# A change to a kernel

A Trainium2 kernel in Tile. Each change is traced through the code before it is run; then its result is given, and at the end why.

## The inputs

From the reference program:

~~~python
D_MODEL = 1024
BATCH = 1
SEQ = 512
DEPTH = 1
N_HEADS_RWKV = 8
HEAD_RWKV = 64
RWKV_WIDTH = N_HEADS_RWKV * HEAD_RWKV
LORA_W = 64
LORA_A = 64
LORA_G = 128
RWKV_GN_EPS = 64e-5
N_HEADS_NSA = 8
N_KV_GROUPS = 2
HEADS_PER_GROUP = N_HEADS_NSA // N_KV_GROUPS
HEAD_NSA = 64
NSA_Q_WIDTH = N_HEADS_NSA * HEAD_NSA
NSA_KV_WIDTH = N_KV_GROUPS * HEAD_NSA
CMP_BLOCK = 32
CMP_STRIDE = 16
CMP_HIDDEN = 128
SEL_BLOCK = 64
N_SELECT = 16
WINDOW = 512
Q_BLOCK = 128
N_BAND = WINDOW // Q_BLOCK + 1
NEG_INF = -1e30
FORCED_SCORE = 1e4
NUM_BUCKETS = 32
MAX_DISTANCE = 1024
N_GROUPS = 4
EXPERTS_PER_GROUP = 8
N_EXPERTS = N_GROUPS * EXPERTS_PER_GROUP
TOP_K_INNER = 2
D_EXPERT = 512
MOE_BLOCK = 128
ALPHA = (2 * DEPTH) ** 0.25
BETA = (8 * DEPTH) ** -0.25
LN_EPS = 1e-5
SHIFT_SPLITS = (RWKV_WIDTH, RWKV_WIDTH, RWKV_WIDTH, LORA_W, LORA_A, LORA_G)
SHIFT_WIDTH = 3 * RWKV_WIDTH + LORA_W + LORA_A + LORA_G
kernel_name = 'hybrid_rwkv7_nsa_hmoe_deepnorm'
~~~

The reference program's inputs, by name, type and shape:

~~~text
x: float32 [1, 512, 1024]
rel_bias: float32 [32, 8]
w_in: float32 [1, 1024, 5144]
shift_mu: float32 [1, 1792]
rw_w0: float32 [1, 512]
rw_w2: float32 [1, 64, 512]
rw_a0: float32 [1, 512]
rw_a2: float32 [1, 64, 512]
rw_g2: float32 [1, 128, 512]
rw_kk: float32 [1, 512]
rw_ka: float32 [1, 512]
rw_rk: float32 [1, 8, 64]
rw_ln_g: float32 [1, 512]
rw_ln_b: float32 [1, 512]
cmp_pe_k: float32 [1, 32, 64]
cmp_w1_k: float32 [1, 2048, 128]
cmp_w2_k: float32 [1, 128, 64]
cmp_pe_v: float32 [1, 32, 64]
cmp_w1_v: float32 [1, 2048, 128]
cmp_w2_v: float32 [1, 128, 64]
w_up_rwkv: float32 [1, 512, 1024]
w_up_nsa: float32 [1, 512, 1024]
w_out: float32 [1, 1024, 1024]
ln1_g: float32 [1, 1024]
ln1_b: float32 [1, 1024]
router_group_w: float32 [1, 1024, 4]
router_group_b: float32 [1, 4]
router_expert_w: float32 [1, 1024, 32]
router_expert_b: float32 [1, 32]
exp_w1: float32 [1, 32, 1024, 512]
exp_w3: float32 [1, 32, 1024, 512]
exp_w2: float32 [1, 32, 512, 1024]
ln2_g: float32 [1, 1024]
ln2_b: float32 [1, 1024]
~~~

## The kernel

This version passes the check below. Parts that the changes do not touch are left out, as marked.

~~~python
import math
from contextlib import ExitStack, nullcontext
import numpy as np
import concourse.bass as bass
import concourse.tile as tile
from concourse import mybir
from concourse._compat import with_exitstack
F32 = mybir.dt.float32
F32R = mybir.dt.float32r
BF16 = mybir.dt.bfloat16
I32 = mybir.dt.int32
AF = mybir.ActivationFunctionType
ALU = mybir.AluOpType
AX = mybir.AxisListType
PSUM = bass.MemoryType.PSUM
DRAM = bass.MemoryType.DRAM
S = 512
D = 1024
NT = S // 128
KD = D // 128
CH = 64
NCH = S // CH
DECAY_C = math.exp(-0.5)
NEG = -1e30
ALPHA = 2.0 ** 0.25
LN_EPS = 1e-5
GN_EPS = 64e-5
T2, T4, T2N = 9, 7, 7
LAT = 2.5
QLAT = 9.0
HOP = 0.8
NZ = 5
LAG = 1.3
NWARM, EARLY, WOFF, FINE = 2, 7, 2, 9
PAIRS, PQ, LF0, LASTF, SC = 11, 2, 2, 1, 2
LASTC, HALFAT = 256, 6
T5_STARTS = [16, 21, 27, 35, 46, 59, 77, 99, 128, 166, 216, 280, 363, 470, 609]
def _const_layout():
    lay, off = {}, 0
    for n, w in (("ident", 128), ("iota64", 64), ("rev32", 32), ("slot", 4), ("tok", 4), ("ones64", 128), ("ones2", 2), ("ma", 64),
                 ("mr", 64), ("lvl", 2 * 64), ("m16", 64), ("eye16", 256), ("rowm", 4), ("t5", 640), ("tri", 128)):
        lay[n] = (off, w)
        off += w
    return lay, off
CL, CW = _const_layout()
CM, CF = CL["ones64"][0], CL["t5"][0]
def _consts():
    c = np.zeros((128, CW), np.float32)
    def put(n, a):
        o, w = CL[n]
        c[:a.shape[0], o:o + w] = a
# ... lines 52 to 80 left out
    def __init__(self, nc, outs):
        self.nc, self.outs = nc, outs or {}
    def __call__(self, name, dst_fn, src):
        if name in self.outs:
            self.nc.sync.dma_start(dst_fn(self.outs[name]), src)
class PEQueue:
    def __init__(self, nc):
        self.e, self.us = nc.tensor, 0.0
    def matmul(self, out, lhsT, rhs, **kw):
        n = 1
        for s in rhs.shape[1:]:
            n *= s
        self.us += max(n, 256) / 2400 if rhs.dtype == F32R else max(4 * n, 128) / 2400
        return self.e.matmul(out, lhsT, rhs, **kw)
    def transpose(self, out, in_, idn):
        self.us += 0.11
        return self.e.transpose(out, in_, idn)
def run_streams(gens, pe):
    END = object()
# ... lines 100 to 103 left out
    while gens:
        c = [g for g in gens if g not in stuck and ready[g] <= clock]
        if not c:
            c = [g for g in gens if g not in stuck]
            assert c, "streams wait for each other"
            clock = min(ready[g] for g in c)
# ... lines 110 to 123 left out
def trunk_kernel(ctx, tc, I, cst, out, dbg_outs=None, stop=None):
# ... lines 125 to 129 left out
    constm = ctx.enter_context(tc.tile_pool(name="constm", bufs=1))
    csm = constm.tile([128, CM], F32, name="csm")
    nc.scalar.dma_start(csm[:, 0:128], cst[:, 0:128])
    keep = ctx.enter_context(tc.tile_pool(name="keep", bufs=1))
    frs = ctx.enter_context(ExitStack())
    wp = ctx.enter_context(tc.tile_pool(name="wp", bufs=1))
    ws = wp.tile([128, 4, 1024], F32, name="ws", tag="wu")
    wps = ctx.enter_context(ExitStack())
    wq = wps.enter_context(tc.tile_pool(name="wq", bufs=1))
    mix = ctx.enter_context(ExitStack())
    const = mix.enter_context(tc.tile_pool(name="const", bufs=1))
    csf = const.tile([128, CF - CM], F32, name="csf")
    def C(n):
        o, w = CL[n]
        return csm[:, o:o + w] if o < CM else csf[:, o - CM:o - CM + w]
    ident = C("ident")
    epsln = constm.tile([128, 2], F32, name="epsln")
    nc.gpsimd.memset(epsln[:, 0:1], LN_EPS)
    nc.gpsimd.memset(epsln[:, 1:2], GN_EPS)
    scr = ctx.enter_context(tc.tile_pool(name="dram", bufs=1, space=DRAM))
    yT = keep.tile([128, 2, 4, S], F32, name="yT", tag="k0")
    yrT, ynT = yT[:, 0], yT[:, 1]
    pst = ctx.enter_context(ExitStack())
    ps = pst.enter_context(tc.tile_pool(name="ps", bufs=1, space=PSUM))
    def bank(tag="w"):
        return ps.tile([128, 512], F32, name="ps_" + tag, tag=tag, bufs={"w": 3, "a": 2}.get(tag, 1))
    def bank_a():
        return bank("a")
    rw = mix.enter_context(tc.tile_pool(name="rw", bufs=1))
    nst = ctx.enter_context(ExitStack())
    ns = nst.enter_context(tc.tile_pool(name="ns", bufs=1))
    xh = keep.tile([128, KD, S], F32R, name="xh", tag="k1")
    xl = keep.tile([128, KD, S], F32R, name="xl", tag="k2")
    xin = []
    for t in range(NT):
        xt = rw.tile([128, D], F32, name="xin", tag="t4", bufs=T4)
        nc.sync.dma_start(xt, x2[t * 128:(t + 1) * 128])
        xin.append(xt)
    prow = const.tile([42, 128], F32, name="prow")
    PR = {}
# ... lines 170 to 178 left out
    prm = const.tile([128, 42], F32, name="prm")
    omm = const.tile([128, 14], F32, name="omm")
    def pr(n, j):
        return prm[:, PR[n] + j:PR[n] + j + 1]
    loads = []
    def load_split(pieces, raw3=None, eng=None, hi_eng=nc.scalar.copy):
        raw = wq.tile([128, 1024], F32, name="wraw", tag="wraw", bufs=2)
        loads.append(0)
        n = (len(loads) + WOFF) % 3
        hi, lo = (ws[:, 2 * n + m].bitcast(F32R) if n < 2 else wq.tile([128, 1024], F32R, name="w%d" % m, tag="w%d" % m) for m in range(2))
        for dst, src in pieces:
            nc.sync.dma_start(dst(raw), src)
        w = raw3 or 1024
        hi_eng(hi[:, :w], raw[:, :w])
        (eng or nc.gpsimd).tensor_sub(lo[:, :w], raw[:, :w], hi[:, :w].bitcast(F32))
        return hi, lo
    def kview(t, w):
        return t[:, :KD * w].rearrange("p (k c) -> p k c", k=KD)
    def zload(c0, w=128, **engs):
        return load_split([(lambda t: kview(t, w), w_in[:, c0:c0 + w].rearrange("(k p) c -> p k c", p=128))], KD * w, **engs)
    warm = rw.tile([128, 1], F32, name="warm")
# ... lines 200 to 205 left out
    for k in range(KD):
        if not k:
            first.append(zload(1536, eng=nc.vector, hi_eng=nc.vector.tensor_copy))
        nc.scalar.copy(xh[:, k, :], xps[k])
# ... lines 210 to 213 left out
    lora = const.tile([128, 512], F32, name="lora")
    nc.sync.dma_start(lora[0:64], I["rw_w2"][0])
    nc.sync.dma_start(lora[64:128], I["rw_a2"][0])
    g2 = const.tile([128, 512], F32, name="g2")
    nc.sync.dma_start(g2, I["rw_g2"][0])
    def parameters():
        p = bank()
        pe.transpose(p[:, 0:42], prow, ident[:42, :42])
        nc.scalar.copy(prm, p[:, 0:42])
        nc.gpsimd.tensor_scalar(omm, prm[:, 0:14], -1.0, 1.0, op0=ALU.mult, op1=ALU.add)
    def mm3(p, ah, al, bh, bl, kd=KD, apart=False):
        n = 0
        pairs = (ah, bh), (al, bh), (ah, bl)
        steps = [[(k, q)] for q in pairs for k in range(kd)] if apart else [[(k, q) for q in pairs] for k in range(kd)]
        for step in steps:
            for k, (a, b) in step:
                pe.matmul(p, a(k), b(k), start=n == 0, stop=n == 3 * kd - 1)
                n += 1
            yield 0.0
    def drain(g):
        for _ in g:
            pass
    done = set()
    zt = {}
    def zblock(key, guard, c0, post, w=128, load=None, late=None):
        def run(wt):
            hi, lo = kview(wt[0], w), kview(wt[1], w)
            p = bank()
            yield from mm3(p[:w], lambda k: hi[:, k, :], lambda k: lo[:, k, :], lambda k: xh[:, k, :], lambda k: xl[:, k, :],
                           apart=key == ("wa",))
            if late:
                yield from need(late)
            if key == ("wa",):
                parameters()
            post(p)
        return key, guard, load or (lambda: zload(c0, w)), run
    def shifted(p, blk, z):
        nc.scalar.activation(z, p, AF.Copy, scale=omm[:, blk:blk + 1])
        nc.vector.scalar_tensor_tensor(z[:, 1:], p[:, :S - 1], prm[:, blk:blk + 1], z[:, 1:],
                                       op0=ALU.mult, op1=ALU.add)
        return z
# ... lines 255 to 267 left out
    def need(*keys):
        while not set(keys) <= done:
            yield None
    def T2t(name):
        return rw.tile([128, S], F32, name=name, tag="t2", bufs=T2)
    def T4t(name, *shape):
        return rw.tile([128] + list(shape), F32, name=name, tag="t4", bufs=T4)
    def c3(t):
        return t.rearrange("p (c t) -> p c t", t=CH)
    def c4(t):
        return t.rearrange("p (m e t) -> p m e t", e=2, t=CH)
    def parts(c):
        b = 64 * (c % 2)
        return slice(b, b + 64), slice(64 - b, 128 - b)
    HS = (slice(0, 64), slice(64, 128))
    zwa = rw.tile([128, S], F32, name="zwa")
    sgl = rw.tile([128, S], F32, name="sgl")
    sts = [rw.tile([128, 128], F32, name="st%d" % i) for i in range(2)]
    for t in sts:
        nc.gpsimd.memset(t, 0.0)
    vpad = rw.tile([128, CH + S], F32, name="vpad")
    nc.gpsimd.memset(vpad[:, 0:CH], 0.0)
    PC = rw.tile([128, 2, NCH], F32, name="PC")
    one = rw.tile([128, CH], F32, name="one")
    nc.gpsimd.memset(one, 1.0)
    def post_wa(p):
        shifted(p, 12, zwa)
        nc.scalar.activation(zwa[0:64], zwa[0:64], AF.Tanh)
    def post_g(p):
        shifted(p, 13, sgl)
        nc.scalar.activation(sgl, sgl, AF.Sigmoid)
    def post_rkv(n, blk):
        def f(p):
            zt[n] = shifted(p, blk, vpad[:, CH:] if n == "v" else rw.tile([128, S], F32, name="z" + n, tag="z" + n, bufs=1))
        return f
# ... lines 303 to 311 left out
    def rwkv_a(j, R):
# ... lines 313 to 329 left out
        P = rw.tile([128, NCH, CH + 1], F32, name="P", tag="P", bufs=1)
# ... lines 331 to 339 left out
        rn = rw.tile([128, 8], F32, name="rn", tag="rn", bufs=1)
# ... lines 341 to 353 left out
        AR = T4t("AR", 4, 4, CH)
# ... lines 355 to 360 left out
        k2 = T2t("k2")
        nc.vector.tensor_scalar(k2, a, -1.0, pr("ka", j), op0=ALU.add, op1=ALU.mult)
        nc.vector.scalar_tensor_tensor(k2, k2, 1.0, k, op0=ALU.add, op1=ALU.mult)
        bb = T2t("bb")
        nc.gpsimd.tensor_mul(bb, kkn, a)
        BK = T4t("BK", 4, 4, CH)
# ... lines 367 to 374 left out
        QA = rw.tile([128, 2, NCH, CH], F32, name="QA", tag="QA", bufs=1)
        QR = T4t("QR", 2, NCH, CH)
# ... lines 377 to 392 left out
        d16 = rw.tile([128, 8, 16], F32, name="d16", tag="d16", bufs=1)
        nc.vector.tensor_reduce(d16, dg.rearrange("p q (k c) -> p q c k", c=16), axis=AX.X, op=ALU.add)
        s1 = scr.tile([8, 128, 16], F32, name="s1", tag="s1", bufs=2)
        nc.sync.dma_start(s1.rearrange("q p c -> p q c"), d16)
        Dm = rw.tile([64, 16, 16], F32, name="Dm", tag="d1k", bufs=1)
        nc.sync.dma_start(Dm.rearrange("p r c -> p (r c)"), s1.rearrange("q (a r) c -> (q a) (r c)", r=16))
        X = rw.tile([64, 2, 16, 16], F32, name="X16", tag="X16", bufs=1)
        nc.gpsimd.tensor_copy(X[:, 0], C("eye16")[0:64].rearrange("p (r c) -> p r c", c=16))
        tm = rw.tile([64, 16, 16], F32, name="tm16", tag="tm16", bufs=1)
# ... lines 402 to 411 left out
        BN = BKc
# ... lines 413 to 423 left out
        s2 = scr.tile([2, 64, 256], F32, name="s2", tag="s2", bufs=2)
        nc.sync.dma_start(s2.rearrange("w p x -> p w x"), X.rearrange("p w r c -> p w (r c)"))
        X2c = rw.tile([128, 16, 16], F32, name="x2c", tag="d1k", bufs=1)
        nc.sync.dma_start(X2c, s2.rearrange("w (q a) (r c) -> (a r) (w q) c", a=8, c=16))
        T = T2t("T").rearrange("p (q t) -> p q t", t=CH)
        TT = T2t("TT").rearrange("p (q t) -> p q t", t=CH)
# ... lines 430 to 437 left out
        UV = T4t("UV", NCH, 128)
        LV = T2t("LV").rearrange("p (m h t) -> p m h t", h=2, t=CH)
# ... lines 440 to 461 left out
        def lm(i):
            return C("lvl")[:, None, 64 * i:64 * i + 64].to_broadcast([128, 8, CH])
        def b8(p):
            return p.rearrange("p (q t) -> p q t", t=CH)
        Z = T2t("Z").rearrange("p (q t) -> p q t", t=CH)
# ... lines 467 to 487 left out
    def rwkv_b(j, R):
# ... lines 489 to 492 left out
        for c in range(NCH):
# ... lines 494 to 496 left out
            if c:
                pe.matmul(rp[:, 0:128], ARc[:, c, :], st, start=True, stop=True)
                rh = rw.tile([128, 2, CH], F32, name="rh", tag="rh", bufs=2)
# ... lines 500 to 509 left out
            if c < NCH - 1:
# ... lines 511 to 521 left out
                if c < NCH - 2:
                    sP = rw.tile([128, 128], F32, name="sP", tag="sP", bufs=2)
# ... lines 524 to 530 left out
        mu = rw.tile([128, 8], F32, name="gnm", tag="gnm", bufs=2)
# ... lines 532 to 537 left out
        va = rw.tile([128, 8], F32, name="gnv", tag="gnm", bufs=2)
# ... lines 539 to 558 left out
    rrow_d = scr.tile([8, 640], F32, name="rrow_d")
    rrep_d = [scr.tile([128, 2, 640], F32, name="rrep%d" % j) for j in range(4)]
    def t2n(name, *shape):
        return ns.tile([128] + list(shape), F32, name=name, tag="t2n", bufs=T2N)
    def repeat(j):
        nc.sync.dma_start(rrep_d[j], rrow_d[j::4][None].to_broadcast([128, 2, 640]))
    def strip(j):
        t = ns.tile([128, 2, S], F32, name="strip", tag="strip", bufs=2)
        r = rrep_d[j]
        nc.sync.dma_start(t, bass.AP(tensor=r.tensor, offset=r.offset + 127, ap=[[1279, 128], [640, 2], [1, S]]))
        return t
    def split2(p, name, dup, scale=1.0, W=S):
        lo = ns.tile([128, W], F32R, name=name + "l", tag=name + "l", bufs=1)
        st = [ns.tile([128, W], F32R, name=name + "h%d" % g, tag=name + "h%d" % g, bufs=1) for g in range(2)]
        for g in range(2):
            nc.scalar.activation(st[g][HS[g]], p[HS[g]], AF.Copy, scale=scale)
            nc.vector.scalar_tensor_tensor(lo[HS[g]], p[HS[g]], scale, st[g][HS[g]].bitcast(F32),
                                           op0=ALU.mult, op1=ALU.subtract)
        for g in range(2):
            nc.gpsimd.dma_start(st[g][HS[1 - g]], st[g][HS[g]] if dup else lo[HS[g]])
        return st, lo
    def post_copy(key, tag, rows, w, func=AF.Copy):
        def f(p):
            zt[key] = ns.tile([128, w], F32, name="zn", tag=tag, bufs=1)
            nc.scalar.activation(zt[key][:rows], p[:rows], func)
        return f
    def post_zc(n, tag):
        def f(p):
            zt["zc" + n] = ns.tile([128, 2, 256], F32, name="zc", tag=tag, bufs=1)
            nc.scalar.copy(zt["zc" + n], p.rearrange("p (i e) -> p e i", e=2))
        return f
    def post_k(n):
        def f(p):
            zt["k%d" % n] = split2(p, "k%d" % n, True)
        return f
    def post_q(p):
        zt["q"] = split2(p, "q", False, scale=0.125)[0]
# ... lines 596 to 599 left out
        def qload(j=j):
            return load_split([(lambda t, g=g: kview(t, 128)[:, :, HS[g]],
                                w_in[:, 1792 + 256 * g + 64 * j:1792 + 256 * g + 64 * j + 64].rearrange("(k p) c -> p k c", p=128))
                               for g in range(2)])
# ... lines 604 to 608 left out
    def nsa():
        t5 = ns.tile([33, 640], F32, name="t5c", tag="strip", bufs=2)
        rb = ns.tile([33, 8], F32, name="rb")
# ... lines 612 to 614 left out
        rrow = ns.tile([8, 640], F32, name="rrow", tag="strip", bufs=2)
# ... lines 616 to 622 left out
        for n in "kv":
# ... lines 624 to 633 left out
            pe0 = ns.tile([16, 128], F32, name="pe0", tag="pe0", bufs=1)
            nc.gpsimd.dma_start(pe0, I["cmp_pe_" + n][0].rearrange("(a e) d -> a (e d)", e=2))
            w2 = ns.tile([128, 64], F32, name="cw2", tag="cw2", bufs=1)
            nc.gpsimd.dma_start(w2, I["cmp_w2_" + n][0])
            w1 = []
            for hf in range(2):
                t = ns.tile([128, KD, 128], F32, name="cw1", tag="strip", bufs=2)
# ... lines 641 to 645 left out
            pe2 = ns.tile([128, 16], F32, name="pe2", tag="pe2", bufs=1)
            nc.vector.tensor_copy(pe2, p[:, 0:16])
            XAs = []
            for hf in range(2):
                XA = t2n("XA", 8, 2, 32)
# ... lines 651 to 664 left out
            hid = ns.tile([128, 2, 32], F32, name="hid", tag="hid", bufs=1)
# ... lines 666 to 668 left out
            if n == "k":
                for g in range(2):
                    pe.matmul(p[HS[g], 0:32], w2, hid[:, g, :], start=True, stop=True)
                kcT = ns.tile([128, 32], F32, name="kcT")
                nc.vector.tensor_copy(kcT, p[:, 0:32])
                kch, kcl = split2(p[:, 0:32], "kc", True, W=32)
            else:
                for g in range(2):
                    pe.matmul(p[32 * g:32 * g + 32, 0:64], hid[:, g, :], w2, start=True, stop=True)
                vc = ns.tile([64, 64], F32, name="vc")
# ... lines 679 to 681 left out
        V = []
# ... lines 683 to 687 left out
        gs = ns.tile([128, 4, 24], F32, name="gs")
        nc.vector.tensor_copy(gs, p[:, 0:96].rearrange("p (i h) -> p i h", i=4))
        done.add("gs")
        def values(n):
            yield from need(("v%d" % n,))
            vt = zt["v%d" % n]
            p = bank()
            for i in range(4):
                pe.transpose(p[:, 128 * i:128 * i + 128], vt[:, 128 * i:128 * i + 128], ident)
            t = ns.tile([128, 4, 128], F32, name="V%d" % n)
            nc.vector.tensor_copy(t, p.rearrange("p (i d) -> p i d", i=4))
            V.append(t)
            done.add("V%d" % n)
            yield 0.0
        yield from values(0)
        def cmp_scores(j, R):
# ... lines 704 to 719 left out
            m = ns.tile([128, 2, 4], F32, name="cm", tag="cm", bufs=2)
# ... lines 721 to 732 left out
        def cmp_transpose(j, R, Pc):
            p = bank()
            for i in range(4):
                pe.transpose(p[0:64, 128 * i:128 * i + 128], Pc[:, i].rearrange("p g c -> p (g c)"), ident)
            PcT = t2n("PcT", S)
            nc.scalar.copy(PcT[0:64], p[0:64])
            return PcT
        def cmp_pv(j, R, PcT):
            R["o"] = bank("o")
            for g in range(2):
                gp = slice(32 * g, 32 * g + 32)
                pe.matmul(R["o"][HS[g], :], vc[gp, :], PcT[gp, :], start=True, stop=False, tile_position=(32 * g, 64 * g))
        def scores(j, R, br, i):
            if j == 0 and br == 1 and i == 0:
                yield from values(1)
                yield from need(("k1",))
# ... lines 749 to 757 left out
            for g, p in enumerate(ps2):
                pt = t2n("pt", S)
                sm = ns.tile([128, 2], F32, name="sm", tag="sm", bufs=6)
# ... lines 761 to 766 left out
                pts.append(pt)
            if (br, i) == (0, 1) and j < 3:
                repeat(j + 1)
            if (br, i) == (1, 1):
# ... lines 771 to 776 left out
        def transposes(j, R, pts, br, i):
            tps = []
            for g in range(2):
                p = bank()
                for kb in range(i + 1):
                    pe.transpose(p[:, 128 * kb:128 * kb + 128], pts[g][:, 128 * kb:128 * kb + 128], ident)
                tp = t2n("tp", 4, 128)
                (nc.scalar.copy if g else nc.vector.tensor_copy)(
                    tp[:, :i + 1], p[:, :128 * i + 128].rearrange("p (b q) -> p b q", q=128))
                tps.append(tp)
            return tps
        def pv(j, R, tps, br, i):
            for kb in range(i + 1):
                for g in range(2):
                    pe.matmul(R["o"][HS[g], 128 * i:128 * i + 128], V[br][:, kb, HS[g]], tps[g][:, kb, :], start=False,
                              stop=br == 1 and i == 3 and kb == 3)
            if (br, i) == (1, 3):
                nc.scalar.copy(ynT[:, j, :], R["o"])
                dbg("y_nsaT", lambda o: o[128 * j:128 * j + 128], ynT[:, j, :])
        units = []
        for j in range(4):
            R = {}
# ... lines 799 to 801 left out
        for s in range(len(units) + 2):
            first = s >= len(units) or units[s][2] is cmp_scores
            def score():
                j, R, f, _, _, a = units[s]
                res[s] = yield from f(j, R, *a)
                yield 0.0
            if not first:
                yield from score()
            if 0 <= s - 2:
                j, R, _, _, f, a = units[s - 2]
                f(j, R, res.pop(s - 2), *a)
            if 0 <= s - 1 < len(units):
                j, R, _, f, _, a = units[s - 1]
                res[s - 1] = f(j, R, res[s - 1], *a)
            if first and s < len(units):
                yield 0.0
                yield from score()
            yield LAT
        nst.close()
        st = yst.enter_context(tc.tile_pool(name="yn", bufs=1))
        zt["ynh"] = st.tile([128, 4, S], F32R, name="ynh")
        zt["ynl"] = st.tile([128, 4, S], F32R, name="ynl")
# ... lines 824 to 827 left out
        zt["keep2"] = ctx.enter_context(tc.tile_pool(name="keep2", bufs=1, side="right"))
        zt["tn"] = zt["keep2"].tile([128, KD, S], F32, name="tn", tag="k3")
        done.add("yn")
    yst = ctx.enter_context(ExitStack())
    zg_d = scr.tile([KD, 128, S], F32, name="zg_d")
    def post_gate_rw(m):
        def f(p):
            t = const.tile([128, S], F32, name="zg", tag="zg", bufs=1)
            nc.scalar.copy(t, p)
            nc.sync.dma_start(zg_d[m], t)
        return f
    def post_gate_n(m):
        def f(p):
            zt["sg"] = zt["st"].tile([128, S], F32, name="sg", tag="sg", bufs=2)
            nc.scalar.activation(zt["sg"], p, AF.Sigmoid)
        return f
    def up_block(m):
        def load():
            return load_split([(lambda t, g=g: t[64 * g:64 * g + 64, 0:512].rearrange("p (k c) -> p k c", k=4),
                                I["w_up_nsa"][0][256 * g:256 * g + 256, 128 * m:128 * m + 128].rearrange("(k p) c -> p k c", p=64))
                               for g in range(2)], 512)
        def run(wt):
            p = bank()
            yield from mm3(p, lambda k: wt[0][:, 128 * k:128 * k + 128], lambda k: wt[1][:, 128 * k:128 * k + 128],
                           lambda k: zt["ynh"][:, k], lambda k: zt["ynl"][:, k], kd=4)
            nc.vector.tensor_mul(zt["tn"][:, m], zt["sg"], p)
        return ("up", m), {"yn"}, load, run
# ... lines 855 to 859 left out
    def pools_up():
        yst.close()
        mix.close()
        mp = zt["mp"] = ctx.enter_context(tc.tile_pool(name="mp", bufs=1, side="right"))
        zt["mh"] = mp.tile([128, KD, S], F32R, name="mh")
        zt["ml"] = mp.tile([128, KD, S], F32R, name="ml")
        m2 = m2st.enter_context(tc.tile_pool(name="m2", bufs=1))
        zt["yrh"] = m2.tile([128, 4, S], F32R, name="yrh")
        zt["yrl"] = m2.tile([128, 4, S], F32R, name="yrl")
# ... lines 869 to 871 left out
        xp = zt["xp"] = ctx.enter_context(tc.tile_pool(name="xp", bufs=1, side="right"))
        zt["x1"] = xp.tile([128, NT, D], F32, name="x1", tag="x1")
        zt["lnst"] = xp.tile([128, NT, 2, 6], F32, name="lnst")
        zt["ring"] = [ctx.enter_context(tc.tile_pool(name="ring" + n, bufs=1, side="right")) for n in "ab"]
        zt["m2"] = m2
    def merge_block(m):
        def load():
            return load_split([(lambda t: t[:, 0:512].rearrange("p (k c) -> p k c", k=4),
                                I["w_up_rwkv"][0][:, 128 * m:128 * m + 128].rearrange("(k p) c -> p k c", p=128))], 512, nc.vector)
# ... lines 881 to 897 left out
    def merged_parts(m):
        nc.scalar.copy(zt["mh"][:, m], zg[m])
        nc.vector.tensor_sub(zt["ml"][:, m], zg[m], zt["mh"][:, m].bitcast(F32))
    def gate(m):
        t = zt["m2"].tile([128, S], F32, name="zg2", tag="zg2", bufs=KD)
        nc.sync.dma_start(t, zg_d[m])
        return t
    def wo_src(c, kh):
        return I["w_out"][0][512 * kh:512 * kh + 512, 256 * c:256 * c + 256].rearrange("(k p) c -> p k c", p=128)
    def wo_mm(p, hi, lo, kh, t):
        ts = slice(128 * t, 128 * t + 128)
        for k in range(4):
            n = 0
            for a, b in ((zt["mh"], hi), (zt["mh"], lo), (zt["ml"], hi)):
                pe.matmul(p, a[:, 4 * kh + k, ts], b[:, 256 * k:256 * k + 256], start=kh + k + n == 0,
                          stop=kh == 1 and k == 3 and n == 2)
                n += 1
    def out_block(c, kh):
        def load():
            return load_split([(lambda t: t.rearrange("p (k c) -> p k c", k=4), wo_src(c, kh))], eng=nc.vector)
# ... lines 918 to 937 left out
    todo, units, slots = list(order), {}, []
    def usrc(n, e):
        return (W1, W3, W2)[n][e].rearrange("(p k) f -> p k f", k=4 if n == 2 else KD)
    def unit(shape, dt=F32):
        pool, tag = slots[0]
        pool = zt.get(pool, pool) if isinstance(pool, str) else pool
        slots.append(slots.pop(0))
        return pool.tile(shape, dt, name="wu", tag=tag)
    def ushape(k):
        return [128, 4, 1024] if k[0] == 2 else [128, KD, 512]
    def prefetch(n):
        for _ in range(n):
            if todo:
                k = todo.pop(0)
                units[k] = unit(ushape(k))
                nc.sync.dma_start(units[k], usrc(*k))
    def quarter(k, q):
        m = ushape(k)[1] // 4
        nc.sync.dma_start(units[k][:, m * q:m * q + m], usrc(*k)[:, m * q:m * q + m])
    def into(t, n=0):
        k = todo.pop(n)
        units[k] = t.rearrange("p k f -> p (k f)").rearrange("p (k f) -> p k f", k=ushape(k)[1])
        return k
    def prefetch_into(ts):
        half = begun[:]
        ks = [begun.pop() if begun else into(t) for t in ts]
        slots.extend(slots[:2])
        del slots[:2]
        for q in range(4):
            for k in ks:
                if k not in half or q < 2:
                    quarter(k, q)
    def prefetch_pair():
        ks = [todo.pop(0), todo.pop(0)]
        m = min(len(todo) // 2, 2)
        if ks[0][0] < 2:
            q = (PQ, PQ, 4)[m]
            pieces = [(k, k + q, 0, 512) for k in range(0, KD, q)]
        else:
            q = [(LF0, 0, 512), (LASTF, 512, 1024 - LASTC), (LASTF, 1024 - LASTC, 1024)] if not m else [(4, 0, 512), (4, 512, 1024)]
            pieces = [(f, f + n, c0, c1) for n, c0, c1 in q for f in range(0, 4, n)]
        for k in ks:
            units[k] = unit(ushape(k))
        for k0, k1, c0, c1 in pieces:
            for k in ks:
                nc.sync.dma_start(units[k][:, k0:k1, c0:c1], usrc(*k)[:, k0:k1, c0:c1])
    def early_loads():
        slots.extend([(keep, "k1"), (keep, "k2"), (zt["ring"][0], "wu"), (keep, "k0"), (zt["keep2"], "k3"), (zt["ring"][1], "wu"), ("ringw", "wu")])
        for k in order[:EARLY]:
            if k == order[HALFAT]:
                first_half()
            todo.remove(k)
            units[k] = unit(ushape(k))
            for q in range(4):
                if k != order[0] or q < 2:
                    quarter(k, q)
                if q % 2:
                    yield
    def first_half():
        half = zt["half"] = hst.enter_context(tc.tile_pool(name="half", bufs=1)).tile([128, 4, 512], F32, name="half")
        nc.sync.dma_start(half, usrc(*order[0])[:, 4:])
        begun.append(into(units[order[0]], todo.index(order[EARLY + 3])))
        for q in (2, 3):
            quarter(begun[0], q)
# ... lines 1002 to 1004 left out
    def early():
        next(el, None)
# ... lines 1007 to 1009 left out
    def chain(f):
        for j in range(4):
            yield from f(j, Rs[j])
# ... lines 1013 to 1019 left out
    pers = ctx.enter_context(tc.tile_pool(name="pers", bufs=1, side="right"))
    lnx = frs.enter_context(tc.tile_pool(name="lnx", bufs=1, side="right"))
    def sm(name, *shape, dt=F32):
        return pers.tile([128] + list(shape), dt, name=name, bufs=1)
    V_ = nc.vector
    wr = lnx.tile([128, KD, 36], F32, name="wr")
    nc.sync.dma_start(wr[:, :, 0:4], I["router_group_w"][0].rearrange("(k p) g -> p k g", p=128))
    nc.sync.dma_start(wr[:, :, 4:36], I["router_expert_w"][0].rearrange("(k p) g -> p k g", p=128))
    br = lnx.tile([128, 36], F32, name="br")
# ... lines 1029 to 1038 left out
    zt["ringw"] = ctx.enter_context(tc.tile_pool(name="ringw", bufs=1))
# ... lines 1040 to 1052 left out
    tri = lnx.tile([128, 128], F32, name="tri")
# ... lines 1054 to 1060 left out
    def table(func):
        nc.scalar.activation(warm2, epsln[:, 0:1], func)
    def first_max(oh, vals, m, r, n):
        V_.scalar_tensor_tensor(oh, vals, m, rev[:, 0:n], op0=ALU.is_equal, op1=ALU.mult)
        V_.tensor_reduce(r, oh, axis=AX.X, op=ALU.max)
    def mt(t, i):
        return mx[:, t, i:i + 1]
# ... lines 1068 to 1071 left out
    gbT = lnx.tile([128, 16], F32, name="gbT")
    nc.scalar.copy(gbT, p[:, 0:16])
    wrb = lnx.tile([128, KD, 36], F32, name="wrb")
    ones = lnx.tile([128, 128], F32, name="ones")
    wsum = lnx.tile([128, 72], F32, name="wsum")
# ... lines 1077 to 1081 left out
    wrs, lgb = (lnx.tile([128, 36], F32, name=n) for n in ("wrs", "lgb"))
    lv = lnx.tile([128, NT, 36], F32, name="lv")
    def logit_sums():
        p = bank("u")
        pe.matmul(p[:, 0:72], ones, wsum, start=True, stop=True)
        nc.scalar.copy(wrs, p[:, 0:36])
        V_.tensor_add(lgb, p[:, 36:72], br)
    pl = bank("r")
    def transposes(t, hf):
        xT = lnx.tile([128, 4, 128], F32, name="xT", tag="xT", bufs=2)
        p = bank_a()
        for k in range(4):
            pe.transpose(p[:, 128 * k:128 * k + 128], x1[:, t, 512 * hf + 128 * k:512 * hf + 128 * k + 128], ident)
        nc.scalar.copy(xT, p.rearrange("p (k t) -> p k t", k=4))
        return xT
    def logits(t, hf, xT):
        for k in range(4):
            mm = pe.matmul(pl[:, 36 * t:36 * t + 36], xT[:, k], wr[:, 4 * hf + k], start=t + hf + k == 0,
                           stop=t == NT - 1 and hf == 1 and k == 3, skip_group_check=True)
        return mm
    def router(t):
# ... lines 1103 to 1116 left out
    def place(t):
        p = bank("u")
        for q in range(t + 1):
            pe.matmul(p[:, 0:32], trib if q == t else oneb, selb[:, q], start=q == 0, stop=q == t)
        last = V_.scalar_tensor_tensor(posm[:, t], p[:, 0:32], 1.0, selb[:, t], op0=ALU.add, op1=ALU.mult)
        nc.scalar.copy(pos[:, t], p[:, 0:32])
        return last
# ... lines 1124 to 1137 left out
    def stats(t, p):
        xs = x1[:, t, 512:]
        V_.scalar_tensor_tensor(xs, xs, ALPHA, p, op0=ALU.mult, op1=ALU.add)
        V_.bn_stats(lnst[:, t, 1], xs)
        V_.bn_aggr(lmv[:, t], lnst[:, t].rearrange("p n s -> p (n s)"))
        nc.scalar.activation(lsd[:, t], lmv[:, t, 1:2], AF.Sqrt, bias=epsln[:, 0:1])
        V_.reciprocal(lsd[:, t], lsd[:, t])
        V_.scalar_tensor_tensor(nmu[:, t], lmv[:, t, 0:1], -1.0, lsd[:, t], op0=ALU.mult, op1=ALU.mult)
        V_.scalar_tensor_tensor(lv[:, t], wrs, nmu[:, t], lgb, op0=ALU.mult, op1=ALU.add)
    def normed(t):
        nc.scalar.activation(x1[:, t], x1[:, t], AF.Identity, scale=lsd[:, t], bias=nmu[:, t])
        nc.scalar.dma_start(xn_d[128 * t:128 * t + 128], x1[:, t])
    xn_d = scr.tile([S, D], F32, name="xn_d")
    table(AF.Sqrt)
    for t in range(NT):
# ... lines 1153 to 1158 left out
        logits(t, 0, xa)
        if not t:
            logit_sums()
        wo_mm(p[:, 256:], *wo2[1], 1, t)
# ... lines 1163 to 1179 left out
    G_ = {}
    def places(e0, ts):
        if e0 not in G_:
            G_[e0] = pers.tile([128, NT, 4, 64], F32R, name="G", tag="G")
        for t in ts:
            V_.tensor_tensor(G_[e0][:, t], posm[:, t, e0:e0 + 4, None].to_broadcast([128, 4, 64]),
                             C("iota64")[:, None, :].to_broadcast([128, 4, 64]), op=ALU.is_equal)
    me = ctx.enter_context(tc.tile_pool(name="me", bufs=1, side="right"))
    places(0, range(NT - 1))
    pk = [bank(b) for b in "wo"]
    def gather_first(t):
        for n in range(2):
            pe.matmul(pk[n], G_[0][:, t, 0:2].rearrange("p e s -> p (e s)").bitcast(F32), x1[:, t, 512 * n:512 * n + 512],
                      start=t == 0, stop=t == NT - 1)
# ... lines 1194 to 1199 left out
            mm = pe.matmul(p[:, 0:256], x1[:, 0, 0:128], x1[:, 0, 0:256], start=True, stop=True)
    places(0, [NT - 1])
    with tc.issue_after(mm.ins):
        gather_first(NT - 1)
    def evacuate(xe, k, p):
        if k % 2:
            return V_.tensor_scalar(xe[:, k], p, gq[:, 0, k:k + 1], gq[:, 1, k:k + 1], op0=ALU.mult, op1=ALU.add)
        else:
            return nc.scalar.activation(xe[:, k], p, AF.Identity, scale=gq[:, 0, k:k + 1], bias=gq[:, 1, k:k + 1])
    def xtile():
        return me.tile([128, KD, 128], F32, name="xe", tag="xe", bufs=3)
    def row_indices(v, n):
        f, idx = (me.tile([128, 1], d, name="ix%d" % j, tag="ix%d" % j, bufs=2) for j, d in enumerate((F32, I32)))
        V_.tensor_scalar(f[0:n], v, 0.0, 4096.0, op0=ALU.is_equal, op1=ALU.mult)
        V_.scalar_tensor_tensor(idx[0:n], v, -1.0, f[0:n], op0=ALU.add, op1=ALU.add)
        return idx
    def gather_rows(v, n):
        idx = row_indices(v, n)
        xg = me.tile([128, D], F32, name="xg", tag="xg", bufs=2)
        nc.gpsimd.memset(xg[0:n], 0.0)
        nc.gpsimd.indirect_dma_start(out=xg[0:n], out_offset=None, in_=xn_d,
                                     in_offset=bass.IndirectOffsetOnAxis(ap=idx[0:n, 0:1], axis=0),
                                     bounds_check=S - 1, oob_is_err=False)
        return xg
    def slot_sums(i, c0, c1):
        G, o = G_[4 * (i // 2)], 2 * (i % 2)
        p = bank()[:, 0:c1 - c0]
        for t in range(NT):
            pe.matmul(p, G[:, t, o:o + 2, :].rearrange("p e s -> p (e s)"), wsp[:, t, i, c0:c1], start=t == 0,
                      stop=t == NT - 1)
        return p
    def pair(i):
        p = slot_sums(i, 0, 6)
        wv = me.tile([128, 2], F32, name="wv", tag="wv", bufs=5)
        for a in range(2):
            hp = slice(64 * a, 64 * a + 64)
            V_.tensor_copy(wv[hp, 1:2], p[hp, 2 * a + 1:2 * a + 2])
            V_.tensor_add(wv[hp, 0:1], p[hp, 2 * a:2 * a + 1], wv[hp, 1:2])
        wvs[i] = wv[:, 0:1]
        if i > 1:
            xgs[i] = gather_rows(p[:, 4:5], 128)
    def turn(xg, xe, n=128):
        last = None
        for h in range(2):
            p = bank()
            for k in range(4):
                pe.transpose(p[:, 128 * k:128 * k + n], xg[0:n, 4 * h + k::KD], ident[:n, :n])
            for k in range(4):
                e = evacuate(xe, 4 * h + k, p[:, 128 * k:128 * k + n])
                last = last if k % 2 else e
        return last
    xes = {0: xtile()}
    xg = me.tile([128, D], F32, name="xg", tag="xg", bufs=2)
    nc.scalar.copy(xg[:, 0:512], pk[0])
    V_.tensor_copy(xg[:, 512:1024], pk[1])
    ia = turn(xg, xes[0])
    wvs, xgs = {}, {}
    xgs[1] = gather_rows(slot_sums(1, 4, 6)[:, 0:1], 128)
    with tc.issue_after(ia.ins), tc.issue_after(iv.ins):
        for t in range(NT):
            weights(t)
    cnt = sm("cnt", 32)
    def lists():
        p = bk("w")
        for t in range(NT):
            pe.transpose(p[0:32, 128 * t:128 * t + 128], posm[:, t], ident)
        nc.scalar.copy(posT[0:32], p[0:32])
        p = bk("w")
        for q in range(NT):
            pe.matmul(p[:, 0:32], oneb, selb[:, q], start=q == 0, stop=q == NT - 1)
        V_.tensor_copy(cnt, p[:, 0:32])
    def overflow_lists():
        ext, one32, ends, off = (sm(n, 32) for n in ("ext", "one32", "ends", "off"))
        V_.tensor_scalar(ext, cnt, 64.0, None, op0=ALU.is_gt)
        for b in range(2, 8):
            V_.scalar_tensor_tensor(ext, cnt, 64.0 * b, ext, op0=ALU.is_gt, op1=ALU.add)
        V_.memset(one32, 1.0)
        V_.tensor_tensor_scan(ends, one32, ext, 0.0, op0=ALU.mult, op1=ALU.add)
        toti = sm("toti", 1, dt=I32)
        V_.tensor_copy(toti, ends[:, 31:32])
        V_.tensor_sub(off, ends, ext)
        V_.tensor_scalar(off, off, -1.0, 64.0, op0=ALU.add, op1=ALU.mult)
        qo = mle
        V_.tensor_add(qo, pos, off[:, None, :].to_broadcast([128, NT, 32]))
        V_.tensor_scalar(qo, qo, 1.0, None, op0=ALU.add)
        V_.scalar_tensor_tensor(qo, pos, 64.0, qo, op0=ALU.is_ge, op1=ALU.mult)
        qp = sm("qp", 2, NT)
        for n, o in ((0, o1), (1, o2)):
            V_.tensor_mul(wse, qo, o)
            V_.tensor_reduce(qp[:, n], wse, axis=AX.X, op=ALU.add)
        return ends, toti, qp
    banks = {"w": ["w"], "h": ["a", "a", "o"], "y": ["r", "u"]}
    def bk(tag):
        t = banks[tag].pop(0)
        banks[tag].append(t)
        return bank(t)
    HALVES = [slice(0, 512), slice(512, 1024)]
    PARTS = [slice(0, 512), slice(512, 1024 - LASTC), slice(1024 - LASTC, 1024)]
    def add_sum(t, n, p):
        xs = x1[:, t, PARTS[n]]
        return V_.scalar_tensor_tensor(xs, xs, 1.0, p, op0=ALU.mult, op1=ALU.add, accum_out=xsum[:, t, n:n + 1])
    def scatter(n, add=None, ts=range(NT), cols=HALVES):
        w = cols[n].stop - cols[n].start
        for t in ts:
            p = bk("w")[:, 0:w]
            pe.matmul(p, ST[:, 128 * t:128 * t + 128], yh[:, 0:w], start=True, stop=False)
            pe.matmul(p, ST[:, 128 * t:128 * t + 128], yl[:, 0:w], start=False, stop=True)
            if add is None:
                V_.tensor_add(x1[:, t, cols[n]], x1[:, t, cols[n]], p)
            else:
                add(t, n, p)
    def row(m, n):
        p = bk("w")
        for k in range(4):
            r = 8 * m + 4 * n + k
            pe.matmul(p[:, 128 * k:128 * k + 128], ident[0:16, r:r + 1].to_broadcast([16, 128]), gb1[0:16], start=True, stop=True)
        return p
    def residual(n):
        g, b = row(0, n), row(1, n)
        for t in range(NT):
            xs = x1[:, t, 512 * n:512 * n + 512]
            V_.scalar_tensor_tensor(xs, xs, ALPHA, g, op0=ALU.mult, op1=ALU.mult)
            V_.scalar_tensor_tensor(xs, b, ALPHA, xs, op0=ALU.mult, op1=ALU.add)
    def fmajor(p):
        return p.rearrange("p (q f) -> p f q", f=4)
    def overflow(ends, toti, qp):
        wu, sl = unit([128, 4096]), unit([128, 1792])
        tot = nc.values_load(toti[0:1, 0:1], min_val=0, max_val=15)
        cur = sm("cur", 1)
        V_.memset(cur, 0.0)
        with tc.For_i(0, tot, 1):
            em = sm("em", 32)
            V_.tensor_scalar(em, ends, 64.0, cur, op0=ALU.mult, op1=ALU.is_le)
            ei = sm("ei", 1)
            V_.tensor_reduce(ei, em, axis=AX.X, op=ALU.add)
            eii = sm("eii", 1, dt=I32)
            V_.tensor_copy(eii, ei)
            er = nc.sync.value_load(eii[0:1, 0:1], min_val=0, max_val=31)
            ioc = sm("ioc", 64)
# ... lines 1339 to 1343 left out
            Gw = pers.tile([128, NT, 64], F32, name="Gw", tag="G")
# ... lines 1345 to 1349 left out
            turn(gather_rows(p[0:64, 0:1], 64), xe, 64)
            hs = []
            for W in (W1, W3):
                w = wu.rearrange("p (k f) -> p k f", k=KD)
                nc.sync.dma_start(w, W[bass.ds(er, 1)].rearrange("e (p k) f -> p (e k) f", k=KD))
                p = bk("h")
                for k in range(KD):
                    pe.matmul(p[0:64], xe[:, k], w[:, k], start=k == 0, stop=k == KD - 1)
                hs.append(p)
            h = sl[0:64, 512:1024].rearrange("p (f q) -> p f q", f=4)
            nc.scalar.activation(h, fmajor(hs[0][0:64]), AF.Silu)
            V_.tensor_mul(h, h, fmajor(hs[1][0:64]))
            p = bk("w")
            for f in range(4):
                pe.transpose(p[:, 64 * f:64 * f + 64], h[:, f], ident[:64, :64])
            hT = sl[:, 1024:1280].rearrange("p (f s) -> p f s", f=4)
            nc.scalar.copy(hT, p[:, 0:256].rearrange("p (f s) -> p f s", f=4))
            p = bk("w")
            for n in range(2):
                for t in range(NT):
                    pe.matmul(p[0:64, 0:1], Gs[:, n, t], wt[:, n, t], start=n + t == 0, stop=n + t == NT)
            wv = sm("wvs", 1)
            V_.tensor_copy(wv[0:64], p[0:64, 0:1])
            p = bk("w")
            for t in range(NT):
                pe.transpose(p[0:64, 128 * t:128 * t + 128], Gw[:, t], ident)
            ST = mh.tile([64, S], F32, name="STs", tag="h")
            V_.tensor_copy(ST, p[0:64])
            w = wu.rearrange("p (k f) -> p k f", k=4)
            nc.sync.dma_start(w, W2[bass.ds(er, 1)].rearrange("e (p k) f -> p (e k) f", k=4))
            ysl = sl[0:64, 0:1024]
            for n in range(2):
                cs = slice(512 * n, 512 * n + 512)
                p = bk("h")
                for f in range(4):
                    pe.matmul(p[0:64], hT[:, f], w[:, f, cs], start=f == 0, stop=f == 3)
                nc.scalar.activation(ysl[:, cs], p[0:64], AF.Copy, scale=wv[0:64])
            for t in range(NT):
                for n, cs in enumerate(PARTS):
                    p = bk("w")[:, 0:cs.stop - cs.start]
                    pe.matmul(p, ST[:, 128 * t:128 * t + 128], ysl[:, cs], start=True, stop=True)
                    add_sum(t, n, p)
            V_.tensor_scalar(cur, cur, 64.0, None, op0=ALU.add)
    def slot_places(es):
        p = bk("w")
        for a in range(2):
            pe.matmul(p[64 * a:64 * a + 64], idb[0:32, es[a]:es[a] + 1].to_broadcast([32, 64]), posT[0:32], start=True, stop=True)
        ST = mh.tile([128, S], F32R, name="ST", tag="ST")
        V_.tensor_scalar(ST, p, C("slot")[:, 0:1], None, op0=ALU.is_equal)
        return ST
    def after(ins):
        return tc.issue_after(ins.ins) if ins else nullcontext()
    hTs = {}
    for up, i in [(u, i) for i in range(14) for u in (1, 0)] + [(1, 14), (1, 15), (0, 14), (0, 15)]:
        es = (2 * i, 2 * i + 1)
        end = i == 15
        if up:
            xe = xes.pop(i)
            hs = []
            for n in range(2):
                w = [units.pop((n, e)) for e in es]
                p = bk("h")
                for k in range(KD):
                    for a in range(2):
                        wk = zt["half"][:, k - 4] if i + n + a == 0 and k > 3 else w[a][:, k]
                        m3 = pe.matmul(p[64 * a:64 * a + 64], xe[:, k, 64 * a:64 * a + 64], wk, start=k == 0, stop=k == KD - 1)
                hs.append(p)
                if not i and not n:
                    residual(0)
                if i > PAIRS:
                    prefetch_pair() if todo else None
                elif i > FINE:
                    prefetch(2)
                else:
                    prefetch_into(w)
            if not i:
                hst.close()
                mh = ctx.enter_context(tc.tile_pool(name="mh", bufs=1))
            h = mh.tile([128, 4, 128], F32, name="h", tag="h")
            nc.scalar.activation(h, fmajor(hs[0]), AF.Silu)
            V_.tensor_mul(h, h, fmajor(hs[1]))
            if i and not end:
                with tc.issue_after(m3.ins):
                    scatter(1, None, range(SC))
            elif not i:
                lists()
                pair(0)
                pair(1)
            p = bk("w")
            for f in range(4):
                pe.transpose(p[:, 128 * f:128 * f + 128], h[:, f], ident)
            hT = xtile()[:, 0:4] if i == 14 else mh.tile([128, 4, 128], F32, name="hT", tag="h")
            hTs[i] = hT
            nc.scalar.copy(hT, p.rearrange("p (f s) -> p f s", f=4))
            if i and not end:
                scatter(1, None, range(SC, NT))
                wv, ST = wvs.pop(i), slot_places(es)
            if not i:
                wv, ST = wvs.pop(i), slot_places(es)
                residual(1)
            if i < 15:
                xes[i + 1] = xtile()
                turn(xgs.pop(i + 1), xes[i + 1])
            if i % 2 == 0 and i < 14:
                places(2 * i + 4, range(NT))
                pair(i + 2)
                pair(i + 3)
            continue
        hT = hTs.pop(i)
        if i == 1:
            over = overflow_lists()
        w = [units.pop((2, e)) for e in es]
        cols = PARTS if end else HALVES
        for n, cs in enumerate(cols):
            last = n == len(cols) - 1
            m = cs.stop - cs.start
            p = bk("y")[:, 0:m]
            with after(mm if n else None):
                for f in range(4):
                    for a in range(2):
                        mm = pe.matmul(p[64 * a:64 * a + 64], hT[:, f, 64 * a:64 * a + 64], w[a][:, f, cs], start=f == 0, stop=f == 3)
            if end and not n:
                scatter(1)
                wv, ST = wvs.pop(i), slot_places(es)
            if last and end:
                overflow(*over)
            elif n and not end:
                scatter(0)
            yh = mh.tile([128, 512], F32R, name="yh", tag="yh")
            yl = mh.tile([128, 512], F32R, name="yl", tag="yl")
            nc.scalar.activation(yh[:, 0:m], p, AF.Identity, scale=wv)
            if last and end:
                nc.scalar.activation(warm2, yh[:, 0:1].bitcast(F32), AF.Sqrt, scale=0.0, bias=epsln[:, 0:1])
            V_.scalar_tensor_tensor(yl[:, 0:m], p, wv, yh[:, 0:m].bitcast(F32), op0=ALU.mult, op1=ALU.subtract)
            if end and not last:
                scatter(n, add_sum, cols=PARTS)
        if i > PAIRS:
            prefetch_pair() if todo else None
        else:
            prefetch(2)
        if i == 14:
            lnq = unit([128, 2, D])
            for n, v in enumerate(("ln2_g", "ln2_b")):
                nc.sync.dma_start(lnq[:, n], I[v][0:1].to_broadcast([128, D]))
    yo = unit([128, NT, D])
    pieces = [HALVES, [slice(0, D)], [slice(0, D)], HALVES]
    last = {}
    def order(eng, fn, *a, **k):
        if eng in last:
            with tc.issue_after(last[eng].ins):
                last[eng] = fn(*a, **k)
        else:
            last[eng] = fn(*a, **k)
    def mean(t, n, p):
        order("v", add_sum, t, n, p)
        y = yo[:, 0]
        if t == 2:
            order("v", V_.reciprocal, lsd[:, 0], lsd[:, 0])
            order("v", V_.tensor_mul, nmr, nmu[:, 0], lsd[:, 0])
        order("v", V_.tensor_scalar, nmu[:, t], xsum[:, t, 0:1], xsum[:, t, 2:3], -1.0 / D, op0=ALU.add, op1=ALU.mult)
        if t == 2:
            order("a", nc.scalar.activation, y, x1[:, 0], AF.Identity, scale=lsd[:, 0], bias=nmr)
            for cs in pieces[0]:
                order("p", nc.gpsimd.tensor_mul, y[:, cs], y[:, cs], lnq[:, 0, cs])
                order("p", nc.gpsimd.tensor_add, y[:, cs], y[:, cs], lnq[:, 1, cs])
        sq = me.tile([128, D], F32, name="sq", tag="xe", bufs=3)
        order("a", nc.scalar.activation, sq, x1[:, t], AF.Square, bias=nmu[:, t], accum_out=lsd[:, t])
        order("a", nc.scalar.activation, lsd[:, t], lsd[:, t], AF.Sqrt, scale=1.0 / D, bias=epsln[:, 0:1])
    V_.tensor_add(xsum[:, :, 0], xsum[:, :, 0], xsum[:, :, 1])
    scatter(2, mean, cols=PARTS)
    for t in range(1, NT):
        y = yo[:, t]
# ... lines 1522 to 1527 left out
_INS = ['x', 'rel_bias', 'w_in', 'shift_mu', 'rw_w0', 'rw_w2', 'rw_a0', 'rw_a2', 'rw_g2', 'rw_kk', 'rw_ka', 'rw_rk',
# ... lines 1529 to 1531 left out
def kernel(**inputs):
# ... lines 1533 to 1537 left out
    aps = {k: nc.dram_tensor(k, a.shape, mybir.dt.from_np(a.dtype), kind="ExternalInput").ap()
           for k, a in arrays.items()}
    out = nc.dram_tensor("out_0_dram", (1, S, D), F32, kind="ExternalOutput").ap()
# ... lines 1541 to 1546 left out
~~~

## The check

Each version is built for the chip and then run in the instruction-level simulator with its race detector on. The run must end, and the outputs must be finite and agree with the reference within bounds. A version can fail by a data race, a semaphore race, a deadlock, NaN or inf, wrong values, a read of memory that it has not written, or a refusal by the build. The simulator fills memory that was never written with NaN and refuses most reads of bytes that still belong to an earlier tile. Tile gives a tile its slot at its first write; tiles of one tag take their slots in the order in which the code first writes them, while other ready work may be reordered; a deadlock over slots is found when the kernel is built.

## Change 1, to the kernel above

~~~diff
--- before.py
+++ after.py
@@ -1264,11 +1264,11 @@
         for t in range(NT):
             pe.transpose(p[0:32, 128 * t:128 * t + 128], posm[:, t], ident)
         nc.scalar.copy(posT[0:32], p[0:32])
+    def overflow_lists():
         p = bk("w")
         for q in range(NT):
             pe.matmul(p[:, 0:32], oneb, selb[:, q], start=q == 0, stop=q == NT - 1)
         V_.tensor_copy(cnt, p[:, 0:32])
-    def overflow_lists():
         ext, one32, ends, off = (sm(n, 32) for n in ("ext", "one32", "ends", "off"))
         V_.tensor_scalar(ext, cnt, 64.0, None, op0=ALU.is_gt)
         for b in range(2, 8):
@@ -1414,8 +1414,10 @@
                         wk = zt["half"][:, k - 4] if i + n + a == 0 and k > 3 else w[a][:, k]
                         m3 = pe.matmul(p[64 * a:64 * a + 64], xe[:, k, 64 * a:64 * a + 64], wk, start=k == 0, stop=k == KD - 1)
                 hs.append(p)
-                if not i and not n:
-                    residual(0)
+                if i < 2 and not n:
+                    residual(i)
+                    if i:
+                        pair(1)
                 if i > PAIRS:
                     prefetch_pair() if todo else None
                 elif i > FINE:
@@ -1434,7 +1436,6 @@
             elif not i:
                 lists()
                 pair(0)
-                pair(1)
             p = bk("w")
             for f in range(4):
                 pe.transpose(p[:, 128 * f:128 * f + 128], h[:, f], ident)
@@ -1446,7 +1447,6 @@
                 wv, ST = wvs.pop(i), slot_places(es)
             if not i:
                 wv, ST = wvs.pop(i), slot_places(es)
-                residual(1)
             if i < 15:
                 xes[i + 1] = xtile()
                 turn(xgs.pop(i + 1), xes[i + 1])
~~~

### Trace

1. Hunks in order.
 - `lists()` loses the count block: one `bk("w")` bank, four matmuls of `oneb` by `selb[:, q]`, and the copy to `cnt`. `overflow_lists()` gains it at its head.
 - The up loop runs `residual(i)` after the first `hs` bank for i = 0 and 1, and `pair(1)` follows at i = 1. Touched: PSUM tag "w", x1 halves, `G_[0]`, `wsp`, tag "wv".
 - `pair(1)` leaves the tail of `lists(); pair(0)`.
 - `residual(1)` leaves the i = 0 block after `slot_places`.

2. Trip order from `for i in range(14) for u in (1, 0)`: up 0, down 0, up 1, down 1, up 2, and so on. Everything put in at "i = 1" therefore runs after all of up 0 and down 0.

3. Does `cnt` reach its readers? Its first reader, `V_.tensor_scalar(ext, cnt, 64.0, ...)`, now sits just below the copy, and `over = overflow_lists()` is called once, at down 1. `cnt = sm("cnt", 32)` is persistent. The matmul operands keep the form that `place` uses. The lines creating `oneb` and `selb` are left out, so their pool is not visible. Nothing printed reads `cnt` earlier.

4. Does `residual(1)` still precede additions to x1[:, :, 512:]? Down 0 at n = 1 calls `scatter(0)`, which touches only columns 0:512, already scaled by `residual(0)` in up 0. The first `scatter(1, None, range(SC))` is in up 1, below the `hs` loop, so it comes after `residual(1)`. Scaling precedes adding; values agree. The raw readers of this half (`gather_first`, the `xn_d` store in `normed`) were traced before the expert loop. This place is sound.

5. Is `wvs[1]` set before its use? `wvs.pop(i)` for i = 1 is in up 1 after the `hs` loop, and `pair(1)` is inside that loop at n = 0. The Python name exists. For i = 1 the `if i > 1` gather is skipped, so no xg tile is involved.

6. Which G does `pair(1)` read? `slot_sums(1, 0, 6)` takes `G_[4 * (1 // 2)]` = `G_[0]`, columns 2:4. The tile comes from `pers.tile([128, NT, 4, 64], F32R, name="G", tag="G")`, with `pers` opened at `bufs=1` and no override: one slot for all G tiles.

7. Who takes that slot next? At the end of up 0, `if i % 2 == 0 and i < 14:` holds with i = 0, so `places(4, range(NT))` creates `G_[4]` and writes it; then `pair(2)` and `pair(3)` read `G_[4]` (4 * (2 // 2) = 4, 4 * (3 // 2) = 4). Before the change, the last readers of `G_[0]` were pair(0) and pair(1), both ahead of `places(4)`. Now a reader of `G_[0]` stands in up 1, behind it.

8. Can Tile order this by running `pair(1)` early? The first write of `G_[4]` needs the slot, released only after all accessors of `G_[0]`, including the four matmuls of `pair(1)`. Those inputs, `G_[0]` and `wsp`, could be ready. Their output, however, is `bank()` with tag "w", three buffers, first written in code order. Ahead of that bank stand the "w" banks of `pair(2)` and `pair(3)`, whose first writes are matmuls reading `G_[4]`.

9. Circle: `G_[4]` write waits for the release of `G_[0]`; that waits for `pair(1)`'s matmuls; their "w" tile must follow `pair(2)`'s "w" tile in first-write order; `pair(2)`'s matmul waits for the `G_[4]` write. Three "w" buffers do not help, because the order of first writes, not the number, ties the knot. The "w" banks of down 0's `slot_places`-fed scatter and of `residual(1)`'s `row` also sit behind `pair(2)`, ahead of `pair(1)`.

10. Could it instead become a stale read of `G_[4]` data through `G_[0]`? That would need the slot to be handed over before `pair(1)`'s reads. The release depends on every accessor, so the slot is withheld rather than overwritten; the wait comes first.

11. Remaining places: the "wv" tag has 5 buffers and its order becomes pair 0, 2, 3, 1, which adds a further ordering tie behind `pair(2)`, in the same direction. The bank rotation of "h" and "y" is unchanged, and the moved count block only shifts one "w" use.

12. Weighing: the residual and count moves are consistent. The `pair(1)` move leaves a reader of `G_[0]` behind the first write of the next tile in a one-slot tag, with a first-write order on "w" that closes a cycle on every schedule. The forecast is a deadlock over slots, expected to be found while the kernel is built.

Verdict before the run: it deadlocks (chance of passing: 3 in 100).

### Result

The version deadlocked.

~~~text
DeadlockException: Deadlock detected!
Tile wu_6741 (needed by I-6742, InstDMACopy from kernel.py::953) is waiting for a slot of tag 'wu' (without tag= or offset=, a tile's tag is its name) of pool 'ringa' (bufs=1); all of that tag's slots are held by wu_5409.
Tile wu_6743 (needed by I-6744, InstDMACopy from kernel.py::953) is waiting for a slot of tag 'k0' of pool 'keep' (bufs=1); all of that tag's slots are held by wu_5532.
Tile wu_6406 (needed by I-6407, InstDMACopy from kernel.py::953) is waiting for a slot of tag 'k1' of pool 'keep' (bufs=1); all of that tag's slots are held by wu_5179.
Tile wu_6408 (needed by I-6409, InstDMACopy from kernel.py::953) is waiting for a slot of tag 'k2' of pool 'keep' (bufs=1); all of that tag's slots are held by wu_5288.
Tile wu_6595 (needed by I-6596, InstDMACopy from kernel.py::953) is waiting for a slot of tag 'wu' (without tag= or offset=, a tile's tag is its name) of pool 'ringw' (bufs=1); all of that tag's slots are held by wu_5554.
Tile G_6116 (needed by I-6117, InstTensorTensor from kernel.py::1185) is waiting for a slot of tag 'G' (without tag= or offset=, a tile's tag is its name) of pool 'pers' (bufs=1); all of that tag's slots are held by G_5890.
Tile xg_6529 (needed by I-6530, InstMemset from kernel.py::1219) is waiting for a slot of tag 'xg' (without tag= or offset=, a tile's tag is its name) of pool 'me' (bufs=2); all of that tag's slots are held by xg_6135, xg_6154.
Tile yh_6197 (needed by I-6199, InstActivation from kernel.py::1480) is waiting for a slot of tag 'yh' (without tag= or offset=, a tile's tag is its name) of pool 'mh' (bufs=1); all of that tag's slots are held by yh_6168.
Tile wu_6597 (needed by I-6598, InstDMACopy from kernel.py::953) is waiting for a slot of tag 'wu' (without tag= or offset=, a tile's tag is its name) of pool 'wp' (bufs=1); all of that tag's slots are held by wu_5813.
[cut]
~~~

## Trying a fix

Steps 7 to 9 found it: G_6116, needed by I-6117 in `places` (line 1185), waits for the one slot of tag 'G', held by G_5890, which is `G_[0]`. `pair(1)` must be traced before `places(4)`; the place after `slot_places` in up 0 does that.

~~~diff
--- before.py
+++ after.py
@@ -1417,6 +1417,4 @@
                 if i < 2 and not n:
                     residual(i)
-                    if i:
-                        pair(1)
                 if i > PAIRS:
                     prefetch_pair() if todo else None
@@ -1448,4 +1446,5 @@
             if not i:
                 wv, ST = wvs.pop(i), slot_places(es)
+                pair(1)
             if i < 15:
                 xes[i + 1] = xtile()
~~~

Every reader of `G_[0]` now precedes `places(4)`, and the "w" bank of `pair(1)` precedes those of `pair(2)`, so the cycle opens. The "wv" order returns to 0, 1, 2, 3. The moves of `residual(1)` and of the count block stay. Their remaining risk is an operand such as `gb1`, `oneb` or `selb` whose left-out allocation ends sooner; likely all three persist. No new tile or space is added. Chance of passing: 91 in 100.

The patched version passed the check.

The pass confirms that the patch cures the fault for the check; the patched version was not run on a chip. It gives up the move of `pair(1)` into up 1. The text's "must be traced before `places(4)`" is too strong: a second "G" buffer, if space allows, would also let `G_[4]` be written first. That `gb1`, `oneb` and `selb` persist was a guess at left-out lines; the pass agrees with it.

## Why change 1 failed

The rule comes from the check's text: tiles of one tag are first written in code order, and a tile gets its slot at its first write, so with `bufs=1` the earlier tile has to be released first. What protected these lines before the change was the tracing order: `pair(0)` and `pair(1)`, the last readers of `G_[0]`, both stood ahead of `places(4)` in up 0. After the change `pair(1)` could not run early either: its "w" bank is first written after that of `pair(2)`, whose matmuls read `G_[4]`, and `G_[4]` waits for the slot that `pair(1)` keeps.

On a chip. The build stops while the instructions are being ordered, so no program exists and nothing reaches a chip.

The trace in hindsight. The forecast was right. Steps 7 to 9 decided it, and they hold. The result supports step 10's answer that the slot is withheld rather than overwritten. Steps 3 and 4, that the count block and `residual(1)` may move, are supported by the patched version, which keeps both moves and passed; no run tested either move alone. The printed part of the message shows the wait for 'G'; it has no line for "w" or "wv", so the return half of the circle in steps 8 and 9, and step 11's extra tie, are read from the code. Step 3 noted that the lines creating `oneb` and `selb` are left out; the finding does not rest on them.

To carry over. When a call that reads a tile is moved later, check whether the tile that needs its slot (with one slot, the next tile of that tag) is now written before the call, and whether any tile that the call must write is queued behind a user of that later tile.
